# A change to a kernel

A Trainium2 kernel in raw Bass. Each change is traced through the code before it is run; then its result is given, and at the end why.

## The inputs

From the reference program:

~~~python
D_MODEL = 1024
BATCH = 1
SEQ = 512
DEPTH = 2
DEC_BATCH = 8
DEC_SEQ = 1
PAST_LEN = 2048
PAGE_SIZE = 128
N_A_LAYERS = DEPTH // 2
N_B_LAYERS = DEPTH - N_A_LAYERS
SSM_GROUP = 16
SSM_GROUPS = D_MODEL // SSM_GROUP
SSM_STATE = 64
DT_MIN = 0.001
DT_MAX = 0.1
N_HEADS = 16
QK_NOPE = 64
QK_ROPE = 32
V_HEAD = 64
Q_LORA = 512
KV_LORA = 256
ROPE_THETA = 10000.0
Q_BLOCK = 128
SM_SCALE = 1.0 / math.sqrt(QK_NOPE + QK_ROPE)
NEG_INF = -1e30
PEER_HEADS = 8
N_KEYS = 128
N_EXPERTS = N_KEYS * N_KEYS
PEER_D_KEY = 256
PEER_TOPK = 16
PEER_TOKEN_BLOCK = 128
EPS = 1e-6
kernel_name = "yoco_s5_mla_peer_adaln_step"
~~~

The reference program's inputs, by name, type and shape:

~~~text
x_prompt: float32 [1, 512, 1024]
x_sample: float32 [8, 1, 1024]
state_ssm_re: float32 [1, 8, 64, 64]
state_ssm_im: float32 [1, 8, 64, 64]
cache_kv_latent: float32 [160, 128, 256]
cache_k_rope: float32 [160, 128, 32]
page_table: int32 [8, 16]
c_prompt: float32 [1, 1024]
c_sample: float32 [8, 1024]
w_mod: float32 [2, 1024, 6144]
b_mod: float32 [2, 6144]
g_norm: float32 [2, 2, 1024]
ssm_a_re: float32 [1, 64, 64]
ssm_a_im: float32 [1, 64, 64]
ssm_log_dt: float32 [1, 64]
ssm_b_re: float32 [1, 64, 64, 16]
ssm_b_im: float32 [1, 64, 64, 16]
ssm_c_re: float32 [1, 64, 16, 64]
ssm_c_im: float32 [1, 64, 16, 64]
ssm_d: float32 [1, 1024]
ssm_w_glu: float32 [1, 1024, 2048]
w_mod_kv: float32 [1024, 2048]
b_mod_kv: float32 [2048]
g_kv_norm: float32 [1024]
w_dkv: float32 [1024, 256]
g_ckv: float32 [256]
w_kr: float32 [1024, 32]
w_ukv: float32 [256, 16, 128]
w_dq: float32 [1, 1024, 512]
g_cq: float32 [1, 512]
w_uq: float32 [1, 512, 1536]
w_o: float32 [1, 1024, 1024]
peer_w_q: float32 [2, 1024, 2048]
peer_keys: float32 [2, 8, 2, 128, 128]
peer_u: float32 [2, 16384, 1024]
peer_v: float32 [2, 16384, 1024]
w_mod_final: float32 [1024, 2048]
b_mod_final: float32 [2048]
g_final: float32 [1024]
~~~

## The kernel

This version passes the check below. Parts that the changes do not touch are left out, as marked.

~~~python
from contextlib import ExitStack
import numpy as np
import concourse.bass as bass
from concourse import mybir
F32 = mybir.dt.float32
I32 = mybir.dt.int32
U32 = mybir.dt.uint32
ALU = mybir.AluOpType
ACT = mybir.ActivationFunctionType
AX = mybir.AxisListType
P = 128
D = 1024
# ... lines 13 to 15 left out
NB = 8
NC9 = 1 + NB
EPS = 1e-6
G = 64
GP = 16
N = 64
TC = 8
CH = SEQ // TC
UC = CH + 2 * NB
# ... lines 25 to 27 left out
TOPK = 16
HQ = PH * 2 * P
N_EXP = N_KEYS * N_KEYS
RING = 6
# ... lines 32 to 47 left out
def program(nc, a):
    with ExitStack() as ctx:
# ... lines 50 to 55 left out
        psum = ctx.enter_context(nc.psum_tensor("psum", [P, 8, 512], F32))
        def at(off, n, p0=0, p1=P):
            assert off + n <= ARENA, (off, n)
            return arena[p0:p1, off:off + n]
# ... lines 60 to 66 left out
        x3s_dram = scratch("xs_after_attention", (NB, D))
        x2_dram = scratch("x_after_layer0", (SEQ, D))
        x2s_dram = scratch("xs_after_layer0", (NB, D))
        o = 0
# ... lines 71 to 76 stand in the diff
        MODB = o; o += 2 * MB
        LAMT = o; o += 8 * (G // 2)
        ST0 = o; o += 2 * (G // 2) * NB
# ... lines 80 to 85 left out
        BL = o; o += G * P
# ... lines 87 to 104 left out
        ident = at(IDENT, P)
# ... lines 106 to 144 left out
        s_in = sem("inputs_loaded")
# ... lines 146 to 198 left out
        def row_no(passes, stage, j):
            slot = row_slot(stage, j)
            before = sum(row_slot(q, m) == slot for q in passes[:passes.index(stage)] for m in range(5))
            return 16 * (before + sum(row_slot(stage, m) == slot for m in range(j + 1)))
# ... lines 203 to 217 left out
        def pairs(eng, first, last, pair):
# ... lines 219 to 221 left out
            with eng.Fori(first // 2 + (first == 0), last // 2) as i:
# ... lines 223 to 236 left out
        RINGP = o; o += RING * 2 * D
        XT = o; o += 2 * D
        HT = o; o += 2 * D
# ... lines 240 to 242 left out
        PMOD = o; o += 6 * D
# ... lines 244 to 246 left out
        CAND = o; o += 256
        ONEH = CAND; o += 256
        BV = o; o += PH * TOPK
# ... lines 250 to 256 stand in the diff
        IDXP = DOTS + 4 * P
        assert IDXP + 2 * P <= R32_END
        FMOD = o; o += 2 * D
        FG = o; o += D
        HSP = o; o += D
# ... lines 262 to 277 stand in the diff
        s_pw = sem("peer_weights_loaded")
        s_pmod = sem("peer_mods_loaded")
        s_pmr = sem("peer_mods_ready")
# ... lines 281 to 286 left out
        s_psc = sem("key_scores_copied")
# ... lines 288 to 293 left out
        landed = [sem(f"expert_row_landed{r}") for r in range(RING)]
        freed = [sem(f"expert_row_used{r}") for r in range(RING)]
        s_dg = sem("weight_diagonals_ready")
        s_yp = sem("peer_sum_closed")
        s_yr = sem("peer_sum_read")
# ... lines 299 to 304 left out
        def slots_of(t):
            return P if t % 5 < 4 else SGRP
# ... lines 307 to 309 left out
        def peer_plan(layer):
            t0 = 5 * layer
            plan = []
            def prep(t, extra, m0):
                for m, what in enumerate(("squares", "means", "roots", "norm", "shifted")):
                    extra[m0 + m].append((what, t))
                extra[m0 + 7].append(("turn", t, 0))
                extra[m0 + 8].append(("turn", t, 1))
                extra[m0 + 9].append(("turned", t))
                for m in range(4):
                    for q in range(4):
                        extra[m0 + 11 + 5 * m + q].append(("query", t, m, q))
                    extra[m0 + 16 + 5 * m].append(("queried", t, m))
                    extra[m0 + 18 + 5 * m].append(("score", t, m))
                    extra[m0 + 20 + 5 * m].append(("scored", t, m))
            first = [[] for _ in range(64)]
            prep(t0, first, 0)
            for steps in first[:21]:
                plan += steps
            plan += [("top", t0, 0, part) for part in range(6)]
            plan += [("shift", t0, 0, 1), ("exps", t0, 0, 1), ("gates", t0, 0, 1)]
            for b in range(5):
                t = t0 + b
                extra = [[] for _ in range(slots_of(t))]
                if b == 0:
                    for m, steps in enumerate(first[21:36]):
                        extra[m // 3] += steps
                    for h in range(1, PH):
                        for part in range(6):
                            extra[6 * h + part - 5].append(("top", t0, h, part))
                        extra[6 * h].append(("shift", t0, h, h + 1))
# ... lines 341 to 352 stand in the diff
                    at_ += 22
                    gap = 1.3 if b == 0 else 1.5 if b == 3 else 1.75
                    for m in range(6 * PH):
                        extra[at_ + int(gap * m)].append(("top", t + 1, *divmod(m, 6)))
                    at_ += int(gap * 6 * PH)
                    extra[at_].append(("shift", t + 1, 0, PH))
                    extra[at_ + 1].append(("exps", t + 1, 0, PH))
# ... lines 360 to 366 stand in the diff
        PLAN = [peer_plan(layer) for layer in range(2)]
        NORMS = ([("s5", 0)] + [("peer0", step[1]) for step in PLAN[0] if step[0] == "squares"]
                 + [("attention", j) for j in range(5)]
                 + [("peer1" if step[0] == "squares" else "final", step[1] - 5) for step in PLAN[1]
                    if step[0] in ("squares", "fsquares")])
        EXPS = [step for plan in PLAN for step in plan if step[0] == "exps"]
# ... lines 373 to 383 left out
        SUB = o; o += 1 + NB
# ... lines 385 to 399 left out
        MH = o; o += 2 * D
# ... lines 401 to 502 left out
        FMODS = PMOD
        FSQ = PTMP
        def out_no(t):
            return t + 1 if t < 5 else 5 + 2 * (t - 5) + 1
        block = ctx.enter_context(nc.Block())
# ... lines 508 to 514 stand in the diff
                    w = a["w_mod"][bass.ds(2 * i + b, 1), :, :].rearrange("o p n -> (o p) n")
                    for k in range(2):
                        if not fresh:
                            sp.wait_ge(s_modmm[b], 2 * i - 1 + k)
# ... lines 519 to 522 left out
                pairs(sp, first, last, pair)
# ... lines 524 to 545 left out
            for b in range(NB):
                for k, rows in enumerate((slice(0, GP), slice(P - GP, P))):
                    sp.dma_start(u2[rows, :, CH + k * NB + b], hsv[:, :, b],
# ... lines 549 to 587 left out
            def peer_loads(layer):
                c0 = (layer * 6 + 3) * D
                sp.dma_start(at(PMOD, 3 * D), mod_dram[0:1, c0:c0 + 3 * D].partition_broadcast(P)
                             ).then_inc(s_pmod, 16)
                sp.dma_start(at(PMOD + 3 * D, 3 * D, 0, NB), mod_dram[1:NC9, c0:c0 + 3 * D]).then_inc(s_pmod, 16)
# ... lines 593 to 604 left out
            def peer_tiles(layer, x_in, xs_in, x_out, xs_out, meanwhile=None):
# ... lines 606 to 617 left out
                t0 = 5 * layer
# ... lines 619 to 629 left out
                for b in range(5):
# ... lines 631 to 636 left out
                    if b == 3:
                        ts_ = t0 + 4
                        sp.wait_ge(s_ph, ts_ + 1)
                        sp.dma_start(ph_dram, at(HT + (ts_ % 2) * D, D, 0, NB)).then_inc(s_shs, 16)
# ... lines 641 to 676 left out
            def attention_sync():
                def gains(rows):
                    sp.dma_start(at(MHT, D, 0, rows), a["g_kv_norm"].partition_broadcast(rows)).then_inc(s_mm1, 16)
# ... lines 680 to 689 left out
                for dst, src, rows in ((WK, "w_k", P), (WV, "w_v", P), (WKT, "w_kt", NOPE)):
                    n_ = a[src].shape[1]
                    sp.dma_start(at(dst, n_, 0, rows), a[src]).then_inc(s_lw, 16)
# ... lines 693 to 741 left out
        def _(pool):
# ... lines 743 to 767 left out
            def gather(t, m, ix):
                n_ = slot_no(t, m)
                r = n_ % RING
                if n_ >= RING:
                    pool.wait_ge(freed[r], n_ // RING)
                pool.indirect_dma_start(ring[r], None, a[f"peer_uv{t // 5}"],
                                        bass.IndirectOffsetOnAxis(ap=ix, axis=0)).then_inc(landed[r], 16)
            def peer_gathers(layer):
                for t in range(5 * layer, 5 * layer + 4):
                    idx = at(IDXP + (t % 2) * P, P).bitcast(I32)
                    for m in range(P):
                        if m % TOPK == 0:
                            pool.wait_ge(s_idx, 8 * t + m // TOPK + 1)
# ... lines 781 to 785 left out
            def attention_pool():
# ... lines 787 to 790 left out
                rows = at(SUB + 1, NB).bitcast(I32)
# ... lines 792 to 808 left out
        def _(act):
# ... lines 810 to 814 left out
            act.wait_ge(s_in, 32)
            act.activation(at(U2 + NPAR, KD * NC9), at(SILU, KD * NC9), ACT.Exp, scale=-1.0).then_inc(s_silu, 1)
# ... lines 817 to 821 left out
            act.activation(small[7], small[6], ACT.Sin, scale=-1.0, bias=stat[:, 60:61]).then_inc(s_sin, 1)
            def mod_evac(first, last):
                def pair(i, b, fresh=False):
# ... lines 825 to 827 left out
                    for q in range(4):
                        ins = act.activation(at(MODO + b * MB + MQ4 * q, MQ4, R32, R32 + NC9), mod_bank(b, q), ACT.Copy)
# ... lines 830 to 833 left out
                pairs(act, first, last, pair)
# ... lines 835 to 845 left out
            for key in [k for k in ROUNDS if WHO[k[0]] == "A"]:
# ... lines 847 to 849 left out
                ps = half(no)
                if kind == "u":
                    for s in range(2):
                        ins = act.activation(
                            u2[64 * s:64 * s + 64, RG * r:RG * (r + 1), 0:CH].rearrange(
                                "p (b g) c -> p b g c", b=4),
                            ps[0:64].rearrange("p b (g c) -> p b g c", g=4)[:, :, :, 64 * s:64 * s + 64], ACT.Copy)
                        if s == 0:
                            link(ins)
                elif kind == "k":
                    if r >= 2:
                        act.wait_ge(s_toep[r - 2], 16 * TC)
                    ins = act.activation(ksb[r % 2].rearrange("p (b g) m -> p b (g m)", b=4), ps[0:GP], ACT.Copy)
                else:
                    if r >= 2:
                        act.wait_ge(s_mm, round_no[("i", r - 2)] + 1)
                    ins = act.activation(minb[r % 2].rearrange("p (b g) m -> p b (g m)", b=4), ps, ACT.Copy)
# ... lines 867 to 870 left out
            for gp in range(2):
                act.activation(hxv[0:64, gp], hpv[64 * gp:64 * gp + 64, 0], ACT.Copy).then_inc(s_hx, 1)
# ... lines 873 to 877 left out
            for j in range(5):
                rows = P if j < 4 else NB
# ... lines 880 to 882 left out
                act.activation(zt[j % 2][:, :, 0:rows],
                               psum[:, 2 * (j % 2):2 * (j % 2) + 2, :].rearrange(
                                   "p b (k t) -> p (b k) t", k=4)[:, :, 0:rows], ACT.Copy).then_inc(s_zc, 1)
                for q in range(4):
# ... lines 887 to 890 left out
                    act.activation(gate[m % 2][0:rows], psum[0:rows, 4 + m % 2, 256:512],
# ... lines 892 to 903 left out
                act.wait_ge(s_ms, norm_no(f"peer{t // 5}", t % 5))
                act.activation(stat[0:R, 2 + t % 2:3 + t % 2], stat[0:R, 2 + t % 2:3 + t % 2], ACT.Sqrt
                               ).then_inc(s_rt, 1)
# ... lines 907 to 913 stand in the diff
                act.wait_ge(s_pq, 4 * t + m + 1)
# ... lines 915 to 921 stand in the diff
                act.wait_ge(s_ps, 4 * t + m + 1)
# ... lines 923 to 929 stand in the diff
                act.wait_ge(s_bv, exp_no(t, h0))
                act.activation(bv, bv, ACT.Exp).then_inc(s_ex, 1)
            def expert_weight(t, m):
                n_ = slot_no(t, m)
                col = at(DOTS + (t % 2) * 2 * P + m, 1)
                wcol = at(DOTS + (t % 2) * 2 * P + P + m, 1)
# ... lines 936 to 938 left out
                if t % 5 < 4:
                    if m == 0:
                        act.wait_ge(s_g, exp_no(t, 0))
                    if t % 5 == 0 and m and m % TOPK == 0:
                        act.wait_ge(s_g, exp_no(t, m // TOPK))
                    gate_ = at(PG + (t % 2) * P + m, 1)
                else:
                    if m == 0:
                        act.wait_ge(s_gs, 16 * (t // 5 + 1))
                    gate_ = at(GS + m, 1)
# ... lines 949 to 955 stand in the diff
                j, R = t - 5, rows_of(t)
                act.wait_ge(s_xn, out_no(t))
                act.activation(at(FSQ, D, 0, R), at(XT + (t % 2) * D, D, 0, R), ACT.Square,
# ... lines 959 to 963 left out
            def peer_act(layer):
                for what, *which in PLAN[layer]:
                    if what == "squares":
                        peer_squares(*which)
                    elif what == "roots":
                        peer_roots(*which)
                    elif what == "turned":
                        peer_turned(*which)
                    elif what == "queried":
                        peer_queried(*which)
                    elif what == "scored":
                        peer_scored(*which)
                    elif what == "exps":
                        peer_exps(*which)
                    elif what == "slot":
                        expert_weight(*which)
                    elif what == "fsquares":
                        final_squares(*which)
                    elif what == "froots":
# ... lines 983 to 991 left out
            def input_copies(j):
                R = rows5(j)
                for m, (ready, done) in enumerate(((s_tx, s_txc),) * 2):
# ... lines 995 to 997 left out
                    act.activation(mht[m][:, :, 0:R], psum[:, 2 * m:2 * m + 2, :].rearrange(
                        "p b (k t) -> p (b k) t", k=4)[:, :, 0:R], ACT.Copy).then_inc(done, 1)
# ... lines 1000 to 1009 left out
            def latent_copies(j):
                R = rows5(j)
                cols = slice(P * j, P * j + R)
                act.wait_ge(s_tl, 2 * j + 1)
                link(act.activation(ckvt[:, :, cols], psum[:, 6, 0:2 * P].rearrange(
                    "p (c t) -> p c t", c=2)[:, :, 0:R], ACT.Copy))
                act.activation(at(KRT + P * j, R, NOPE, QKD), psum[NOPE:QKD, 6, 2 * P:2 * P + R], ACT.Copy
                               ).then_inc(s_tlc, 1)
                act.wait_ge(s_tl, 2 * j + 2)
                act.activation(at(MCQT, QL).rearrange("p (k t) -> p k t", k=4)[:, :, 0:R],
                               psum[:, 7, :].rearrange("p (k t) -> p k t", k=4)[:, :, 0:R], ACT.Copy
                               ).then_inc(s_tlc, 1)
                act.wait_ge(s_q, j + 1)
                act.activation(at(MQ, NH * QKD, 0, R), psum[0:R, 0:3, :].rearrange("p b n -> p (b n)"), ACT.Copy
                               ).then_inc(s_qc, 1)
                act.wait_ge(s_tqh, j + 1)
                dst = qtm[0:QKD, :, cols] if j < 4 else qts[0:QKD]
                act.activation(dst, psum[0:QKD, 0:4, :].rearrange("p b (h t) -> p (b h) t", h=4)[:, :, 0:R],
                               ACT.Copy).then_inc(s_tqhc, 1)
            def attention_act():
# ... lines 1030 to 1039 left out
                act.activation(qlt.rearrange("p c b h -> p c h b"),
                               psum[:, 5, 0:2 * NH * NB].rearrange("p (c h b) -> p c h b", c=2, h=NH), ACT.Copy
                               ).then_inc(s_qlc, 1)
                for h in range(0, NH, 2):
                    act.wait_ge(s_ktp, h // 2 + 1)
                    act.activation(kt_[0:NOPE, h, :], psum[0:NOPE, h // 2 % 4, :], ACT.Copy).then_inc(s_kta, 1)
                for n_ in range(NTILE * NH):
# ... lines 1047 to 1051 left out
                    act.activation(at(PP + (n_ % 2) * SEQ, w), psum[:, n_ % 2, 0:w], ACT.Exp, scale=SM_SCALE,
# ... lines 1053 to 1076 left out
            def cache_copy(eng, b, q, copy, done):
# ... lines 1078 to 1081 left out
                copy(krts[NOPE:QKD, 512 * q:512 * (q + 1)], psum[0:ROPE, 4 + q % 2, :], ACT.Copy).then_inc(done, 1)
# ... lines 1083 to 1086 left out
        def _(dve):
# ... lines 1088 to 1184 left out
            for gp in range(2):
                rows = slice(64 * gp, 64 * gp + 64)
# ... lines 1187 to 1218 left out
            for r in range(NR):
                no = round_no[("i", r)]
                dve.wait_ge(s_mm, no + 1)
                ps = half(no)[:, :, 0:4 * UC].rearrange("p b (g c) -> p b g c", g=4)
                for k in range(2):
                    for gp in range(2):
                        src = ps[64 * k:64 * k + 64, :, gp:4:2, :]
                        rows = slice(64 * gp, 64 * gp + 64)
# ... lines 1227 to 1275 left out
            for r in range(NR):
                no = round_no[("y", r)]
                dve.wait_ge(s_mm, no + 1)
                ps = half(no).rearrange("p b (g t q) -> p (b g) t q", g=4, t=TC)
# ... lines 1280 to 1283 left out
                dve.tensor_tensor(ys, ys, ps[64:64 + NB, :, 0, :], ALU.add).then_inc(s_evV, 1)
            dve.wait_ge(s_x5, 48 + 16 * 5)
            for j in range(5):
                rows = P if j < 4 else NB
                tb = glu_t[j % 2]
                for q in range(4):
                    m = 4 * j + q
                    dve.wait_ge(s_sg, m + 1)
                    dve.tensor_tensor(tb[0:rows, 256 * q:256 * (q + 1)], psum[0:rows, 4 + m % 2, 0:256],
                                      gate[m % 2][0:rows], ALU.mult).then_inc(s_ga, 1)
                dve.wait_ge(s_ga, 4 * (j + 1))
                ga = mod_a if j < 4 else at(BL + 5 * D, D, 0, NB)
                tt(tb[0:rows], tb[0:rows], ga, ALU.mult)
                xr = at(BL + j * D, D, 0, rows)
                dve.tensor_tensor(xr, xr, tb[0:rows], ALU.add).then_inc(s_x1, 1)
# ... lines 1299 to 1305 left out
            def peer_norm(t):
                R = rows_of(t)
                st = stat[0:R, 2 + t % 2:3 + t % 2]
                x, h = at(XT + (t % 2) * D, D, 0, R), at(HT + (t % 2) * D, D, 0, R)
                sc = at(PMOD + (D if R == P else 4 * D), D, 0, R)
# ... lines 1311 to 1313 left out
            def peer_shifted(t):
                R = rows_of(t)
                h, sh = at(HT + (t % 2) * D, D, 0, R), at(PMOD + (0 if R == P else 3 * D), D, 0, R)
# ... lines 1317 to 1334 left out
            def peer_top(t, h, part):
                R = rows_of(t)
                topv = at(TOPV, 2 * TOPK, 0, R).rearrange("p (s k) -> p s k", s=2)
                topi = at(TOPI, 2 * TOPK, 0, R).bitcast(U32).rearrange("p (s k) -> p s k", s=2)
                topf = at(TOPI + 32, 2 * TOPK, 0, R).rearrange("p (s k) -> p s k", s=2)
                cand = at(CAND, TOPK * TOPK, 0, R)
                bp = at(BP, TOPK, 0, R).bitcast(U32)
                pairs3 = [R, TOPK, TOPK]
                ab = at(AB, 2 * TOPK, 0, R)
                oh = at(ONEH, 512, 0, R).rearrange("p (k m) -> p k m", m=TOPK)
                if part == 0:
                    dve.wait_ge(s_psc, 4 * t + h // 2 + 1)
                if part < 2:
                    best16([(ssb[0:R, 2 * h + s, :], topv[:, s], topi[:, s]) for s in range(2)], part)
                elif part == 2:
                    both(dve.tensor_copy(topf, topi),
                         dve.tensor_tensor(cand.rearrange("p (a b) -> p a b", a=TOPK),
                                           topv[:, 0].unsqueeze(2).to_broadcast(pairs3),
                                           topv[:, 1].unsqueeze(1).to_broadcast(pairs3), ALU.add))
                    best16([(cand, at(BV + h * TOPK, TOPK, 0, R), bp)], 0)
                elif part == 3:
                    best16([(cand, at(BV + h * TOPK, TOPK, 0, R), bp)], 1)
                elif part == 4:
                    abi = at(AB + 32, 2 * TOPK, 0, R).bitcast(U32)
                    both(dve.tensor_scalar(abi[:, 0:TOPK], bp, 4, None, ALU.logical_shift_right),
                         dve.tensor_scalar(abi[:, TOPK:2 * TOPK], bp, TOPK - 1, None, ALU.bitwise_and))
                    link(dve.tensor_copy(ab, abi))
                    tt(oh, ab.unsqueeze(2).to_broadcast([R, 2 * TOPK, TOPK]),
                       iota16[0:R].unsqueeze(1).to_broadcast([R, 2 * TOPK, TOPK]), ALU.is_equal)
                else:
                    halves = [oh[:, s * TOPK:(s + 1) * TOPK] for s in range(2)]
# ... lines 1366 to 1368 left out
                    idx = at(IDXP + (t % 2) * P + h * TOPK, TOPK, 0, R).bitcast(I32)
                    dve.scalar_tensor_tensor(out=idx, in0=ab[:, 0:TOPK], scalar=float(N_KEYS),
                                             in1=ab[:, TOPK:2 * TOPK], op0=ALU.mult, op1=ALU.add).then_inc(s_idx, 1)
                    dve.wait_ge(s_idx, 8 * t + h + 1)
            def peer_shift(t, h0, h1):
                R, n_ = rows_of(t), h1 - h0
                bv = at(BV + h0 * TOPK, n_ * TOPK, 0, R).rearrange("p (h k) -> p h k", h=n_)
                mx = at(CAND, n_, 0, R)
                link(dve.tensor_copy(mx, bv[:, :, 0]))
                dve.tensor_tensor(bv, bv, mx.unsqueeze(2).to_broadcast([R, n_, TOPK]), ALU.subtract
                                  ).then_inc(s_bv, 1)
            def peer_gates(t, h0, h1):
                R, n_ = rows_of(t), h1 - h0
                bv = at(BV + h0 * TOPK, n_ * TOPK, 0, R).rearrange("p (h k) -> p h k", h=n_)
                g = at(PG + (t % 2) * P + h0 * TOPK, n_ * TOPK, 0, R).rearrange("p (h k) -> p h k", h=n_)
# ... lines 1384 to 1388 left out
                dve.tensor_tensor(g, bv, sums.unsqueeze(2).to_broadcast([R, n_, TOPK]), ALU.mult).then_inc(s_g, 1)
            def expert_dot(t, m):
                n_ = slot_no(t, m)
                r = n_ % RING
                h = at(HT + (t % 2) * D, D) if t % 5 < 4 else at(HSP, D)
                u = ring[r][:, 0:D]
                if t % 5 == 4 and m == 0:
                    dve.wait_ge(s_shb, 16 * NB * (t // 5 + 1))
# ... lines 1397 to 1413 stand in the diff
                dve.wait_ge(s_sq, norm_no("final", j))
                dve.tensor_scalar(stat[0:R, 45 + j:46 + j], stat[0:R, 40 + j:41 + j], 1.0 / D, EPS, ALU.mult,
                                  ALU.add).then_inc(s_ms, 1)
# ... lines 1417 to 1435 left out
            def peer_dve(layer):
                t0 = 5 * layer
                dve.wait_ge(s_pmod, 48 * (layer + 1))
                for m in (1, 4):
                    R = P if m == 1 else NB
                    sc = at(PMOD + m * D, D, 0, R)
# ... lines 1442 to 1448 left out
                for what, *which in PLAN[layer]:
                    if what == "means":
                        peer_means(*which)
                    elif what == "norm":
                        peer_norm(*which)
                    elif what == "shifted":
                        peer_shifted(*which)
                    elif what == "top":
                        peer_top(*which)
                    elif what == "shift":
                        peer_shift(*which)
                    elif what == "gates":
                        peer_gates(*which)
                    elif what == "slot":
                        expert_dot(*which)
                    elif what == "out":
                        peer_out(*which)
                    elif what == "added":
                        peer_added(*which)
                    elif what == "fmeans":
                        final_means(*which)
                    elif what == "final":
                        final_norm(*which)
                    elif what == "shifted_out":
# ... lines 1473 to 1535 left out
            def attention_dve():
# ... lines 1537 to 1579 left out
                for b in range(NB + 1):
# ... lines 1581 to 1593 left out
                    if b >= 1:
                        c = b - 1
                        dve.wait_ge(s_cT, c + 1)
                        ps = psum[:, 6, 0:17 * NH].rearrange("p (r h) -> p r h", r=17)
                        link(dve.tensor_copy(pts[:, 0:16], ps[:, 0:16]))
                        dve.tensor_copy(pts[0:NB, 16], ps[0:NB, 16]).then_inc(s_cTc, 1)
# ... lines 1600 to 1639 left out
            def attention_out(j):
                R = rows5(j)
                x = at(MX + (j % 2) * D, D, 0, R)
                ga = at(MH + (0 if j < 4 else D), D, 0, R)
# ... lines 1644 to 1653 left out
        def _(pe):
            def mod_products(first, last, places):
                def pair(i, b, fresh=False):
# ... lines 1657 to 1660 left out
                    for k in range(KD):
                        for q in range(4):
                            ins = pe.matmul(mod_bank(b, q), silu[:, k, :], w[k // 4][:, k % 4, MQ4 * q:MQ4 * (q + 1)],
                                            start=(k == 0), stop=False, skip_group_check=True)
                        if k == KD // 2 - 1:
                            ins.then_inc(s_modmm[b], 1)
                    for q in range(4):
                        ins = pe.matmul(mod_bank(b, q), ones[0:1, 0:NC9], at(MODB + b * MB + MQ4 * q, MQ4, 0, 1),
                                        start=False, stop=True, skip_group_check=True)
                    ins.then_inc(s_modmm[b], 1)
                pairs(pe, first, last, pair)
# ... lines 1672 to 1677 left out
            for no, (kind, r) in enumerate(ROUNDS):
                if no >= 2:
                    wait_copied(pe, ROUNDS[no - 2])
                ps = half(no)
                if kind == "u" and r == 0:
                    pe.wait_ge(s_in, 32)
# ... lines 1684 to 1699 left out
                for gl in range(RG):
                    g = RG * r + gl
                    bank, slot = gl // 4, gl % 4
                    last = slot == 3
                    if kind == "u":
                        ins = pe.transpose(ps[0:64, bank, P * slot:P * (slot + 1)],
                                           h5[:, g].rearrange("p j q -> p (j q)"), ident)
                    elif kind == "k":
                        ins = pe.matmul(ps[0:GP, bank, P * slot:P * (slot + 1)], bl[:, g, TC - 1, :],
                                        cl[:, g, 0:TC, :], start=True, stop=True)
                    elif kind == "m":
                        ins = pe.transpose(ps[:, bank, P * slot:P * (slot + 1)],
                                           bl[:, g].rearrange("p s q -> p (s q)"), ident)
                    elif kind == "i":
                        ins = pe.matmul(ps[:, bank, UC * slot:UC * (slot + 1)], minb[r % 2][:, gl, :], u2[:, g, :],
                                        start=True, stop=True)
                    else:
                        out = ps[0:CH + NB, bank, P * slot:P * (slot + 1)]
# ... lines 1718 to 1721 left out
            for j in range(5):
                rows = P if j < 4 else NB
# ... lines 1724 to 1727 left out
                for k in range(KD):
                    ins = pe.transpose(psum[:, 2 * (j % 2) + k // 4, P * (k % 4):P * (k % 4) + rows],
                                       z[:, P * k:P * (k + 1)], ident[0:rows, 0:rows])
                ins.then_inc(s_zt, 1)
                pe.wait_ge(s_zc, j + 1)
                for q in range(4):
# ... lines 1734 to 1739 left out
                    for k in range(KD):
                        ins = pe.matmul(psum[0:rows, 4 + m % 2, :], zt[j % 2][:, k, 0:rows],
                                        wglu[:, k, :], start=(k == 0), stop=(k == KD - 1))
                    ins.then_inc(s_gm, 1)
            def peer_turn(t, half_):
                R = rows_of(t)
                h = at(HT + (t % 2) * D, D, 0, R)
                if half_ == 0:
                    pe.wait_ge(s_ph, t + 1)
# ... lines 1749 to 1755 stand in the diff
            def peer_query(t, m, q):
                R = rows_of(t)
                if q == 0:
# ... lines 1759 to 1761 left out
                        pe.wait_ge(s_pqc, 4 * t + m - 1)
                    if m == 0 and t % 5 == 0:
                        pe.wait_ge(s_pw, 48 * (t // 5 + 1))
# ... lines 1765 to 1771 stand in the diff
                    ins.then_inc(s_pq, 1)
            def peer_score(t, m):
                R = rows_of(t)
                n_ = 4 * t + m
                pe.wait_ge(s_pqc, n_ + 1)
# ... lines 1777 to 1795 stand in the diff
                    pe.sem_inc(s_yp, 1)
            def peer_pe(layer):
                for what, *which in PLAN[layer]:
                    if what == "turn":
                        peer_turn(*which)
                    elif what == "query":
                        peer_query(*which)
                    elif what == "score":
                        peer_score(*which)
                    elif what == "slot":
                        expert_value(*which)
            def input_transposes(j):
# ... lines 1808 to 1810 left out
                for m in range(2):
                    pe.wait_ge(s_hin, 2 * j + m + 1)
                    h = at(MH + m * D, D, 0, R)
                    for k in range(KD):
                        ins = pe.transpose(psum[:, 2 * m + k // 4, P * (k % 4):P * (k % 4) + R],
                                           h[:, P * k:P * (k + 1)], ident[0:R, 0:R])
# ... lines 1817 to 1827 left out
            def head_queries(j):
# ... lines 1829 to 1833 left out
                for c in range(2):
                    pe.transpose(psum[:, 6, P * c:P * c + R], kvr[:, P * c:P * (c + 1)], ident[0:R, 0:R])
                pe.transpose(psum[0:QKD, 6, 2 * P:2 * P + R], kvr[:, KVC - QKD:KVC], ident[0:R, 0:R]
                             ).then_inc(s_tl, 1)
                pe.wait_ge(s_kvr, 2 * j + 2)
                for k in range(QL // P):
                    ins = pe.transpose(psum[:, 7, P * k:P * k + R], at(MCQ + P * k, P, 0, R), ident[0:R, 0:R])
# ... lines 1841 to 1851 left out
            def head_transposes(j):
                R = rows5(j)
                pe.wait_ge(s_qr, j + 1)
                for h in range(NH):
                    ins = pe.transpose(psum[0:QKD, h // 4, P * (h % 4):P * (h % 4) + R],
                                       at(MQ + QKD * h, QKD, 0, R), ident[0:R, 0:R])
                ins.then_inc(s_tqh, 1)
            def attention_pe():
# ... lines 1860 to 1898 left out
                for n_ in range(NTILE * NH + 2):
                    if n_ < NTILE * NH:
# ... lines 1901 to 1906 left out
                        pe.matmul(psum[:, n_ % 2, P * i:w], ident, at(MASK, P), start=False, stop=True,
                                  skip_group_check=True).then_inc(s_S, 1)
# ... lines 1909 to 1932 left out
                for b in range(NB + 1):
                    if b < NB:
                        ck = CK[b % 2]
                        pe.wait_ge(s_ck[b % 2], 32 * (b // 2 + 1))
                        for q in range(5):
                            if q < 4:
                                pe.wait_ge(s_ctv if q % 2 else s_cta, 2 * b + q // 2) if 2 * b + q // 2 else None
                                for c in range(2):
                                    for r in range(4):
                                        pe.transpose(psum[:, 2 * (q % 2) + c, P * r:P * (r + 1)],
                                                     at(ck + (4 * q + r) * KVL + P * c, P), ident)
                                for r in range(4):
                                    ins = pe.transpose(psum[0:ROPE, 4 + q % 2, P * r:P * (r + 1)],
                                                       at(ck + ROWK + (4 * q + r) * ROPE, ROPE), ident)
# ... lines 1947 to 1950 left out
                    if b >= 1:
# ... lines 1952 to 1955 left out
                        for r in range(17):
                            n_ = P if r < 16 else NB
                            ins = pe.transpose(psum[0:n_, 6, NH * r:NH * (r + 1)], sc[:, P * r:P * r + n_],
                                               ident[0:NH, 0:NH])
# ... lines 1960 to 1970 left out
                        for c in range(2):
                            ins = pe.transpose(psum[:, 7, KVL + NH * c:KVL + NH * (c + 1)],
                                               at(OL + P * c, P, 0, NH), ident[0:NH, 0:NH])
# ... lines 1974 to 1999 left out
            def project(j):
# ... lines 2001 to 2004 left out
                for k in range(KD):
                    ins = pe.transpose(psum[:, 6 + k // 4, P * (k % 4):P * (k % 4) + R], at(OO + P * k, P, 0, R),
                                       ident[0:R, 0:R])
# ... lines 2008 to 2019 left out
def host_inputs(i):
    f = lambda x: np.ascontiguousarray(x)
    i = {k: np.asarray(v) for k, v in i.items()}
    arr = {}
# ... lines 2024 to 2030 stand in the diff
    twice = lambda x: np.concatenate([x, x], 0)
    cols = [twice(i["ssm_a_re"][0].T), twice(i["ssm_a_im"][0].T), np.broadcast_to(i["ssm_log_dt"][0][None], (P, G))]
    for n in ("ssm_b_re", "ssm_b_im"):
        cols.append(twice(i[n][0].transpose(1, 0, 2).reshape(N, G * GP)))
    for n in ("ssm_c_re", "ssm_c_im"):
        cols.append(twice(i[n][0].transpose(2, 0, 1).reshape(N, G * GP)))
    arr["s5_par"] = f(np.concatenate(cols, 1))
# ... lines 2038 to 2041 left out
    st = np.stack([i["state_ssm_re"][0], i["state_ssm_im"][0]])
# ... lines 2043 to 2048 left out
    for l in range(2):
        arr[f"peer_uv{l}"] = np.concatenate([i["peer_u"][l], i["peer_v"][l]], 1)
    arr["w_dkv"] = f(np.concatenate([i["w_dkv"], i["w_kr"]], 1).reshape(KD, P, KVL + ROPE).transpose(1, 0, 2)
# ... lines 2052 to 2059 left out
    inv = (np.float32(10000.0) ** (-np.arange(0, ROPE, 2, dtype=np.float32) / np.float32(ROPE))).astype(np.float32)
    pos = np.concatenate([np.arange(SEQ), np.full(P, PAST)]).astype(np.float32)
    ang = pos[:, None] * inv
    cs = np.stack([np.cos(ang), np.sin(ang)], 1).astype(np.float32).reshape(5, P, ROPE).transpose(1, 0, 2)
    mask = np.where(np.arange(P)[None] <= np.arange(P)[:, None], 0, -1e30)
    smask = np.tile(np.where(np.eye(NB) > 0, 0, -1e30).reshape(1, -1), (P, 1))
    arr["rope_mask"] = np.concatenate([cs.reshape(P, -1), mask, smask, np.arange(P)[:, None] % 8], 1
                                      ).astype(np.float32)
    arr["pages"] = f(np.repeat(i["page_table"], 8, 1).T).astype(np.int32)
# ... lines 2069 to 2091 left out
~~~

## The check

Each version is built for the chip and then run in the instruction-level simulator with its race detector on. The run must end, and the outputs must be finite and agree with the reference within bounds. A version can fail by a data race, a semaphore race, a deadlock, NaN or inf, wrong values, a read of memory that it has not written, or a refusal by the build. The simulator fills memory that was never written with NaN and refuses most reads of bytes that still belong to an earlier tile. The race detector takes semaphore waits and drains, with what follows from them, as order. Queue order serves between TensorE's matmuls and transposes, except in the row-tile case below; on another engine it does not order a compute instruction's write after an earlier compute instruction's read, whatever the distance. It also counts as data races, when nothing orders them, two engines on one PSUM bank and 32-partition quadrant, reads included; two matmuls from different row tiles of one tiling mode into one bank and quadrant; and two Pool instructions in which different Q7 cores both read or both write the same 16 partitions, the cores being counted from each operand's start partition. A wait on an engine's compute instruction covers its earlier compute instructions. Most reads of SBUF or PSUM bytes last written under another tensor's name are refused, padding included.

## Change 1, to the kernel above

~~~diff
--- before.py
+++ after.py
@@ -71,6 +71,7 @@
         IDENT = o; o += P
         IOTA = o; o += TOPK
         SEL = o; o += NB
+        EYE = o; o += 32
         SILU = o; o += KD * NC9
         ONES = o; o += 16
         STAT = o; o += 64
@@ -250,7 +251,7 @@
         BP = o; o += 32
         AB = o; o += 64
         PG = o; o += 2 * P
-        DIAG = o; o += RING * P
+        DIAG = o; o += RING * 32
         IXS = o; o += SGRP
         GS = o; o += SGRP
         DOTS = LAMT
@@ -262,16 +263,19 @@
         assert o <= ARENA, o
         def rows_of(t):
             return P if t % 5 < 4 else NB
-        def acc_of(t):
-            return psum[:, 6:8, :] if t % 2 else psum[:, 0:2, :]
+        def acc_of(t, i, c):
+            q = 32 * (2 * (t % 2) + c)
+            return psum[q:q + 32, i, :]
+        def sums_read(t):
+            return sum(8 if k % 5 < 4 else 1 for k in range(t + 1))
         wq = at(WQ, KD * HQ).rearrange("p (m k n) -> p m k n", m=4, k=KD)
         keys = at(KEYS, 2 * PH * P).rearrange("p (h n) -> p h n", h=2 * PH)
         ring = [at(RINGP + r * 2 * D, 2 * D) for r in range(RING)]
         qt = [at(QT + i * 4 * P, 4 * P).rearrange("p (h t) -> p h t", h=4) for i in range(2)]
         htr = at(HTR, D).rearrange("p (k t) -> p k t", k=KD)
         ssb = at(SSB, 2 * PH * P).rearrange("p (h n) -> p h n", h=2 * PH)
-        diag = at(DIAG, RING * P).rearrange("p (r n) -> p r n", r=RING)
-        iota16, sel8 = at(IOTA, TOPK), at(SEL, NB)
+        diag = at(DIAG, RING * 32).rearrange("p (r n) -> p r n", r=RING)
+        iota16, sel8, eye32 = at(IOTA, TOPK), at(SEL, NB), at(EYE, 32)
         idx_dram = nc.dram_tensor("sample_idx", (NB, P), I32, kind="Internal").ap()
         gw_dram = scratch("sample_gates", (NB, P))
         ph_dram = scratch("peer_sample_in", (NB, D))
@@ -341,12 +345,12 @@
                         extra[6 * h + 1].append(("exps", t0, h, h + 1))
                         extra[6 * h + 2].append(("gates", t0, h, h + 1))
                 if b:
-                    k = 2 if b < 4 else 1
-                    extra[k].append(("out", t - 1))
-                    extra[k + 1].append(("added", t - 1))
+                    for i in range(4):
+                        extra[1 + i].append(("out", t - 1, i))
+                    extra[5].append(("added", t - 1))
                     if layer:
                         for m, what in enumerate(("fsquares", "fmeans", "froots", "final", "shifted_out")):
-                            extra[k + 2 + m].append((what, t - 1))
+                            extra[min(6 + m, slots_of(t) - 1)].append((what, t - 1))
                 if b < 4:
                     at_ = 40 if b == 0 else 10
                     prep(t + 1, extra, at_)
@@ -360,7 +364,7 @@
                     extra[at_ + 2].append(("gates", t + 1, 0, PH))
                 for m in range(slots_of(t)):
                     plan += extra[m] + [("slot", t, m)]
-            plan += [("out", t0 + 4), ("added", t0 + 4)]
+            plan += [("out", t0 + 4, 0), ("added", t0 + 4)]
             if layer:
                 plan += [(what, t0 + 4) for what in ("fsquares", "fmeans", "froots", "final", "shifted_out")]
             return plan
@@ -508,7 +512,7 @@
         @block.sync
         def _(sp):
             sp.dma_start(at(SILU, KD * NC9), a["c_t"]).then_inc(s_in, 16)
-            sp.dma_start(at(IDENT, P + TOPK + NB), a["consts"]).then_inc(s_in, 16)
+            sp.dma_start(at(IDENT, P + TOPK + NB + 32), a["consts"]).then_inc(s_in, 16)
             sp.dma_start(par, a["s5_par"]).then_inc(s_par, 16)
             def mod_loads(first, last, places):
                 def pair(i, b, fresh=False):
@@ -907,7 +911,7 @@
             def peer_turned(t):
                 R = rows_of(t)
                 act.wait_ge(s_pt, t + 1)
-                act.activation(htr[:, :, 0:R], psum[:, 2:4, :].rearrange("p b (k t) -> p (b k) t", k=4)[:, :, 0:R],
+                act.activation(htr[:, :, 0:R], psum[:, 4:6, :].rearrange("p b (k t) -> p (b k) t", k=4)[:, :, 0:R],
                                ACT.Copy).then_inc(s_ptc, 1)
             def peer_queried(t, m):
                 R = rows_of(t)
@@ -915,7 +919,7 @@
                 if 4 * t + m >= 2:
                     act.wait_ge(s_ps, 4 * t + m - 1)
                 act.activation(qt[m % 2][:, :, 0:R],
-                               psum[:, 2 + m % 2, :].rearrange("p (h t) -> p h t", h=4)[:, :, 0:R],
+                               psum[:, 4 + m % 2, :].rearrange("p (h t) -> p h t", h=4)[:, :, 0:R],
                                ACT.Copy).then_inc(s_pqc, 1)
             def peer_scored(t, m):
                 R = rows_of(t)
@@ -923,7 +927,7 @@
                 if t:
                     act.wait_ge(s_idx, 8 * (t - 1) + 2 * m + 2)
                 act.activation(ssb[0:R, 4 * m:4 * m + 4, :].rearrange("p h n -> p (h n)"),
-                               psum[0:R, 4 + m % 2, :], ACT.Copy).then_inc(s_psc, 1)
+                               psum[0:R, 6 + m % 2, :], ACT.Copy).then_inc(s_psc, 1)
             def peer_exps(t, h0, h1):
                 R = rows_of(t)
                 bv = at(BV + h0 * TOPK, (h1 - h0) * TOPK, 0, R)
@@ -949,7 +953,7 @@
                 act.activation(wcol, col, ACT.Copy, scale=gate_).then_inc(s_gl, 1)
                 act.wait_ge(s_gl, 2 * n_ + 2)
                 if t % 5 < 4:
-                    act.activation(diag[:, n_ % RING, :], ident, ACT.Copy, scale=wcol).then_inc(s_dg, 1)
+                    act.activation(diag[:, n_ % RING, :], eye32, ACT.Copy, scale=wcol).then_inc(s_dg, 1)
                 else:
                     act.activation(diag[:, n_ % RING, 0:NB], sel8, ACT.Copy, scale=wcol).then_inc(s_dg, 1)
             def final_squares(t):
@@ -1397,17 +1401,22 @@
                 dve.wait_ge(landed[r], 16 * (n_ // RING + 1))
                 dve.scalar_tensor_tensor(out=u, in0=u, scalar=1.0, in1=h, op0=ALU.mult, op1=ALU.mult,
                                          accum_out=at(DOTS + (t % 2) * 2 * P + m, 1)).then_inc(s_dots, 1)
-            def peer_out(t):
+            def peer_out(t, i):
                 R = rows_of(t)
-                y = at(HT + (t % 2) * D, D, 0, R)
-                ga = at(PMOD + (2 if R == P else 5) * D, D, 0, R)
-                ps = acc_of(t)[0:R].rearrange("p b n -> p (b n)")
-                dve.wait_ge(s_yp, t + 1)
-                dve.tensor_tensor(y, ps, ga, ALU.mult).then_inc(s_yr, 1)
+                if i == 0:
+                    dve.wait_ge(s_yp, t + 1)
+                for c in range(2):
+                    r, cols = slice(32 * i, 32 * i + 32), 512 * c
+                    if t % 5 < 4:
+                        dve.tensor_tensor(at(HT + (t % 2) * D + cols, 512, r.start, r.stop), acc_of(t, i, c),
+                                          at(PMOD + 2 * D + cols, 512, r.start, r.stop), ALU.mult).then_inc(s_yr, 1)
+                if t % 5 == 4:
+                    dve.tensor_tensor(at(HT + (t % 2) * D, D, 0, R), psum[64 * (t % 2):64 * (t % 2) + R, 0:2, :].rearrange("p b n -> p (b n)"),
+                                      at(PMOD + 5 * D, D, 0, R), ALU.mult).then_inc(s_yr, 1)
             def peer_added(t):
                 R = rows_of(t)
                 y, x = at(HT + (t % 2) * D, D, 0, R), at(XT + (t % 2) * D, D, 0, R)
-                dve.wait_ge(s_yr, t + 1)
+                dve.wait_ge(s_yr, sums_read(t))
                 dve.tensor_tensor(x, x, y, ALU.add).then_inc(s_xn, 1)
             def final_means(t):
                 j, R = t - 5, rows_of(t)
@@ -1749,7 +1758,7 @@
                     if t:
                         pe.wait_ge(s_pqc, 4 * t)
                 for k in range(4 * half_, 4 * half_ + 4):
-                    ins = pe.transpose(psum[:, 2 + k // 4, P * (k % 4):P * (k % 4) + R], h[:, P * k:P * (k + 1)],
+                    ins = pe.transpose(psum[:, 4 + k // 4, P * (k % 4):P * (k % 4) + R], h[:, P * k:P * (k + 1)],
                                        ident[0:R, 0:R])
                 if half_:
                     ins.then_inc(s_pt, 1)
@@ -1765,7 +1774,7 @@
                     if m == 2 and t % 5 == 0:
                         pe.wait_ge(s_lw, LATE_Q[t // 5])
                 for k in range(KD):
-                    ins = pe.matmul(psum[:, 2 + m % 2, P * q:P * q + R],
+                    ins = pe.matmul(psum[:, 4 + m % 2, P * q:P * q + R],
                                     wq[:, m, k, P * q:P * (q + 1)], htr[:, k, 0:R],
                                     start=(k == 0), stop=(k == KD - 1))
                 if q == 3:
@@ -1777,19 +1786,26 @@
                 if n_ >= 2:
                     pe.wait_ge(s_psc, n_ - 1)
                 for q in range(4):
-                    ins = pe.matmul(psum[0:R, 4 + m % 2, P * q:P * (q + 1)], qt[m % 2][:, q, 0:R],
+                    ins = pe.matmul(psum[0:R, 6 + m % 2, P * q:P * (q + 1)], qt[m % 2][:, q, 0:R],
                                     keys[:, 4 * m + q, :], start=True, stop=True)
                 ins.then_inc(s_ps, 1)
             def expert_value(t, m):
                 R, n_ = rows_of(t), slot_no(t, m)
                 r, last = n_ % RING, m == slots_of(t) - 1
-                acc = acc_of(t)[0:R]
                 if m == 0 and t >= 2:
-                    pe.wait_ge(s_yr, t - 1)
+                    pe.wait_ge(s_yr, sums_read(t - 2))
                 pe.wait_ge(s_dg, n_ + 1)
-                for c in range(2):
-                    ins = pe.matmul(acc[:, c, :], diag[:, r, 0:R], ring[r][:, D + 512 * c:D + 512 * (c + 1)],
-                                    start=(m == 0), stop=last, skip_group_check=True)
+                if t % 5 < 4:
+                    for c in range(2):
+                        for i in range(4):
+                            rows = slice(32 * i, 32 * i + 32)
+                            ins = pe.matmul(acc_of(t, i, c), diag[rows, r, :],
+                                            ring[r][rows, D + 512 * c:D + 512 * (c + 1)],
+                                            start=(m == 0), stop=last, skip_group_check=True)
+                else:
+                    for c in range(2):
+                        ins = pe.matmul(psum[64 * (t % 2):64 * (t % 2) + R, c, :], diag[:, r, 0:R], ring[r][:, D + 512 * c:D + 512 * (c + 1)],
+                                        start=(m == 0), stop=last, skip_group_check=True)
                 ins.then_inc(freed[r], 1)
                 if last:
                     pe.wait_ge(freed[r], n_ // RING + 1)
@@ -2024,7 +2040,8 @@
     c9 = np.concatenate([i["c_prompt"], i["c_sample"]], 0)
     arr["c_t"] = f(c9.T.reshape(KD, P, NC9).transpose(1, 0, 2)).reshape(P, KD * NC9)
     arr["consts"] = np.concatenate([np.eye(P), np.tile(np.arange(TOPK), (P, 1)),
-                                    np.arange(P)[:, None] // 16 == np.arange(NB)[None]], 1).astype(np.float32)
+                                    np.arange(P)[:, None] // 16 == np.arange(NB)[None],
+                                    np.arange(P)[:, None] % 32 == np.arange(32)[None]], 1).astype(np.float32)
     w = np.concatenate([i["w_mod"][0], i["w_mod"][1], i["w_mod_kv"], i["w_mod_final"]], 1)
     arr["w_mod"] = f(w.reshape(KD, P, NMB, MB).transpose(2, 1, 0, 3)).reshape(NMB, P, KD * MB)
     arr["b_mod"] = np.concatenate([i["b_mod"][0], i["b_mod"][1], i["b_mod_kv"], i["b_mod_final"]]).reshape(NMB, MB)
~~~

### Trace

**1. The diff, hunk by hunk.**
- `EYE`: 32 new columns after `SEL`, so everything laid out later moves up 32 floats.
- `DIAG`: from `RING * P` to `RING * 32`.
- `acc_of(t, i, c)`: quadrant `32 * (2 * (t % 2) + c)`, bank i. `sums_read(t)`: cumulative `s_yr` count. Views `diag` and `eye32`.
- Plan: `out` in four parts at slots 1 to 4, `added` at 5, the final steps from 6, clamped to the last slot. The tail gets `("out", t0 + 4, 0)`.
- `consts` DMA: 32 more columns.
- ACT: `turned` and `queried` read banks 4 and 5, `scored` reads 6 and 7, and the diagonal comes from `eye32`.
- DVE: `peer_out` in parts; `peer_added` waits on `sums_read(t)`.
- PE: turns and queries in banks 4 and 5, scores in 6 and 7; `expert_value` as eight K=32 matmuls, or two K=128 ones for samples.
- Host: `consts` gains `p % 32 == n`.

**2. Constants.** Does `eye32` hold written data? `IDENT`, `IOTA`, `SEL`, `EYE` are consecutive, 128+16+8+32 = 184 columns, and the DMA writes `P + TOPK + NB + 32` = 184. The host concatenates the same widths in that order. ACT has run `act.wait_ge(s_in, 32)`, which covers both loads on `s_in`. The DRAM declaration of `consts` is not printed.

**3. Space.** `DIAG` drops from 768 to 192 floats, while `EYE` adds 32. The peer layout shrinks by 544 floats. `DOTS = LAMT` moves with its base. Other phases' totals cannot be formed; their growth is at most 128 bytes.

**4. Values of the tiled product.** For i=1, `diag[32:64, r, :]` is a 32x32 diagonal with w[32+n] at row n, since `eye32[p, n]` is p % 32 == n and `scale=wcol` is per partition. Moving rows 32:64 hold v for the same tokens, so output row n is w[32+n] * v[32+n]. At t=0 it lands in quadrant 0 for c=0 and quadrant 1 for c=1, bank 1. `peer_out(0, 1)` writes HT partitions 32:64, columns 0 and 512, from those places. i=3 lands in bank 3 and goes to partitions 96:128. The mapping agrees.

**5. Accumulation flags.** Does one `start` clear another open group? The Trainium skill's PSUM page says a first matmul clears the bits of the whole bank on the quadrants written. For t=0 the eight groups occupy banks 0 to 3 × quadrants 0 and 1, one group each. t=1 uses quadrants 2 and 3. Each pair has one group, so no clear reaches a neighbour. Samples use banks 0 and 1 in quadrant 0 (t=4) or 2 (t=9), again one group per pair.

**6. Row tiles.** Do different row tiles meet in one bank and quadrant? Row tile 32i writes only bank i, for every t, c and m. Repeats over m come from the same row tile, where queue order serves. Sample matmuls use K=128: at t=4 they enter quadrant 0 of banks 0 and 1, last used by t=2. `pe.wait_ge(s_yr, sums_read(2))` stands before them, and DVE's reads at t=2 followed `s_yp`. At t=6 the wait is `sums_read(4)` = 33. At t=9 it is `sums_read(7)`. Those waits order the change of mode.

**7. Operand legality.** Tile positions are (32i, q), both at 0, 32, 64 or 96; the skill's TensorE page names those four starts for rows and columns. Stationary and moving operands both start at 32i. Output is 512 fp32, exactly one bank. Position 96 is new in the printed lines and a builder restriction on it is unseen, which leaves a small risk. On DVE there is one PSUM input and one SBUF input, so no two SBUF inputs in different quadrants arise. The sample read spans banks 0 and 1 on eight partitions.

**8. `s_yr` arithmetic.** Tiles 0 to 3 give 4 parts × 2 halves = 8 each; a sample tile gives 1. `peer_out(4, 0)` skips the first branch and increments once. `sums_read(0)`=8, `sums_read(3)`=32, `sums_read(4)`=33, `sums_read(9)`=66. All increments come from DVE in order. `peer_added(t)` waits for exactly the running total, so no wait is met early. Unprinted users of `s_yr` are not visible.

**9. DVE reads beside PE writes.** At b=1, DVE reads t=0's quadrants 0 and 1 while PE fills quadrants 2 and 3 of the same banks. Distinct quadrants do not collide. At b=4, DVE reads t=3's quadrants 2 and 3 while PE fills quadrant 0. The reverse case, t=5 starting in 2 and 3, waits on `sums_read(3)`.

**10. Moved banks 4 to 7.** Who read bank 4 or 5 before the first turn? GLU: ACT's gate reads and DVE's `psum[0:rows, 4 + m % 2, 0:256]`. The turn waits on `s_ph` at 1, a DVE increment after those reads in DVE's queue; DVE itself waited on `s_sg`, covering ACT's reads. Later turns wait on `s_pqc` at 4t, which covers the query copies in 4 and 5. Scores alternate 6 and 7 with `pe.wait_ge(s_psc, n_ - 1)`. Accumulators no longer share any of those banks. For attention, `input_transposes` waits on `s_hin`; whether DVE raises it is not printed. Its name and place suggest the norm's output, which would follow every `out`.

**11. Plan and deadlock.** In a sample tile the slots number `SGRP`: `sel8` gives 16 rows to each of 8 samples, and each sample has 128 experts, so 8 slots. Parts go at 1 to 4, `added` at 5, final steps at 6, 7, 7, 7, 7. All indices exist. `out(t-1, 0)` waits for `s_yp` = t, raised by PE after tile t-1's last slot, which comes earlier in the plan. `froots` waits for `fmeans`, both before slot 7 on each engine. In ordinary tiles `shifted_out` sits at 10, appended before `prep`'s `squares` at 10. `NORMS` is rebuilt from the plan's order. No cycle appears.

**12. HT and ring reuse.** `peer_norm(t + 1)` overwrites y of t-1 at slot 13, after `added` at 5; its own waits are partly unprinted. `freed` rides on the last of the eight matmuls; the skill states that matmuls complete in program order, so the increment covers the other seven. `peer_out` overwrites h only after `s_yp`, which follows all dots through `s_dots` and `s_dg`.

**13. Weighing.** No fault followed from a printed line. The riskiest new access is four row tiles writing PSUM concurrently; `return psum[q:q + 32, i, :]` gives each row tile its own bank and closes it, with `sums_read(t - 2)` guarding reuse. Remaining doubt is a builder limit at partition 96 and unseen waits on the recounted `s_yr`. The forecast is a pass.

Verdict before the run: it passes the check (chance of passing: 77 in 100).

### Result

The version passed the check. It also gave the right result on a Trainium2 chip.

## Why change 1 passed

A near version failed with a data race:

~~~text
PsumBankConflict: PSUM bank conflict (core 0): PE WRITE(psum) and the earlier DVE READ(psum) both use PSUM bank 0, partitions 0-31, and nothing orders them: the earlier instruction is DVE instruction #4319 and engine PE is only synchronized with DVE instructions through #4318.
Prior Instruction I-20035 : DVE TensorTensor wait:S[peer_sum_closed]>=9 out=[dt.float32@arena_set+34896:[[53200, 32], [1, 512]]] in=[dt.float32@psum_set:[[4096, 32], [1, 512]], dt.float32@arena_set+41040:[[53200, 32], [1, 512]]] op=AluOpType.mult  update:S[peer_sum_read]++1
[cut]
~~~

From that version to this one:

~~~diff
--- before.py
+++ after.py
@@ -1412,5 +1412,5 @@
                                           at(PMOD + 2 * D + cols, 512, r.start, r.stop), ALU.mult).then_inc(s_yr, 1)
                 if t % 5 == 4:
-                    dve.tensor_tensor(at(HT + (t % 2) * D, D, 0, R), psum[0:R, 0:2, :].rearrange("p b n -> p (b n)"),
+                    dve.tensor_tensor(at(HT + (t % 2) * D, D, 0, R), psum[64 * (t % 2):64 * (t % 2) + R, 0:2, :].rearrange("p b n -> p (b n)"),
                                       at(PMOD + 5 * D, D, 0, R), ALU.mult).then_inc(s_yr, 1)
             def peer_added(t):
@@ -1805,5 +1805,5 @@
                 else:
                     for c in range(2):
-                        ins = pe.matmul(psum[0:R, c, :], diag[:, r, 0:R], ring[r][:, D + 512 * c:D + 512 * (c + 1)],
+                        ins = pe.matmul(psum[64 * (t % 2):64 * (t % 2) + R, c, :], diag[:, r, 0:R], ring[r][:, D + 512 * c:D + 512 * (c + 1)],
                                         start=(m == 0), stop=last, skip_group_check=True)
                 ins.then_inc(freed[r], 1)
~~~

The easiest place to break was tile 9, the odd sample tile. PE can start it while DVE still reads tile 8's sums. At m == 0, PE's only wait on `s_yr` is for `sums_read(t - 2)`, here `sums_read(7)` = 32 + 1 + 24 = 57, which covers tiles 0 to 7 and none of tile 8. Its `s_dg` wait there needs only slot 0's diagonal, and the plan puts slot 0 before part 0 of tile 8's `out`.

Tile 8 is even, so `q = 32 * (2 * (t % 2) + c)` puts its sums in quadrants 0 and 1. The sample lines use `64 * (t % 2)`, which is 64 for t = 9: quadrant 2, last used by tile 7, whose reads the 57 covers.

The near version wrote `psum[0:R, c, :]` for both sample tiles. Its message shows a DVE read waiting `S[peer_sum_closed]>=9`, so t = 8, with 32 partitions by 512 columns at the start of `psum`: part 0, c = 0. PE knew DVE only through #4318, one short of #4319. The message does not give the PE write's id, but the repair moves only the odd sample tile, so the write in bank 0 is a c = 0 matmul of tile 9. Tile 4 was safe even there, because tile 3 lies in quadrants 2 and 3.

The rule is in the message and in the Trainium skill's PSUM page: two engines on one bank and quadrant must be ordered, reads included.

The trace in hindsight. The forecast was right. Steps 5 and 6 decided it: tile 9 in quadrant 2 of banks 0 and 1, with `sums_read(7)` before it. The totals 33 and 66, the 184 columns and the 544 floats recount correctly.

Step 9 tested tiles 0/1 and 3/4 but not 8/9, the pair that failed in the near version; step 13 likewise named the row tiles rather than the sample lines as the riskiest access.

Step 10 rested on left-out lines for `s_hin` and for who raises `s_ph`; step 8 on unseen users of `s_yr`; step 2 on the unprinted `consts` declaration. The result settles these for this build, along with step 7's doubt about position 96, which the chip run answers too.

To carry over. When PSUM accumulators alternate between quadrant pairs by tile parity and the reuse wait reaches back two tiles, check that the odd-shaped last tile follows the same parity, for each layer, against the tile whose sums are still being read.
